# Double-buffering the shared-expert output rows in the tail phase and spreading the load of expert 2 over three steps

A Trainium2 kernel in raw Bass, reviewed for correctness before it was run.

## The reference

~~~python
import math
import jax, jax.numpy as jnp
from jax import lax
import numpy as np
D_MODEL = 1024
BATCH = 1
SEQ = 1024
DEPTH = 1
GRID_W = 64
CTX_LEN = 256
HEAD_DIM = 64
DIFF_HEADS = 4
DIFF_V_DIM = 2 * HEAD_DIM
GQA_HEADS = 8
GQA_KV_HEADS = 2
MIX_WIDTH = DIFF_HEADS * DIFF_V_DIM + GQA_HEADS * HEAD_DIM
IN_SIZES = (DIFF_HEADS * 2 * HEAD_DIM, DIFF_HEADS * 2 * HEAD_DIM, DIFF_HEADS * DIFF_V_DIM,
            GQA_HEADS * HEAD_DIM, GQA_KV_HEADS * HEAD_DIM, GQA_KV_HEADS * HEAD_DIM)
IN_WIDTH = sum(IN_SIZES)
ROPE_THETA = 10000.0
Q_BLOCK = 128
N_EXPERTS = 64
N_GROUPS = 8
TOPK_GROUPS = 4
TOP_K = 8
EXPERT_DIM = 256
SHARED_DIM = 256
ROUTED_SCALE = 2.5
EXPERT_BLOCK = 256
N_MOD = 6
EPS = 1e-6
kernel_name = "hybrid_diffattn_gqa_moe_dit_block"
def rmsnorm(x, g):
    xf = x.astype(jnp.float32)
    y = xf * lax.rsqrt(jnp.mean(xf * xf, axis=-1, keepdims=True) + EPS)
    return (y * g.astype(jnp.float32)).astype(x.dtype)
def modulate(h, shift, scale):
    return h * (1.0 + scale) + shift
def rope_rotate(x, ang):
    q = ang.shape[-1]
    shape = (1, ang.shape[0]) + (1,) * (x.ndim - 3) + (q,)
    cos = jnp.cos(ang).reshape(shape).astype(x.dtype)
    sin = jnp.sin(ang).reshape(shape).astype(x.dtype)
    a, b = x[..., :q], x[..., q:]
    return jnp.concatenate([a * cos - b * sin, a * sin + b * cos], axis=-1)
def rope_2d(x, ang_row, ang_col):
    half = x.shape[-1] // 2
    return jnp.concatenate([rope_rotate(x[..., :half], ang_row),
                            rope_rotate(x[..., half:], ang_col)], axis=-1)
def attend(q, k, v, scale):
    b, s, hq, d = q.shape
    hk, dv = k.shape[2], v.shape[-1]
    g = hq // hk
    nblk = s // Q_BLOCK
    qb = q.reshape(b, nblk, Q_BLOCK, hk, g, d).swapaxes(0, 1)
    def one_block(qi):
        sc = jnp.einsum("bqhgd,bkhd->bhgqk", qi, k, preferred_element_type=jnp.float32) * scale
        p = jax.nn.softmax(sc, axis=-1).astype(v.dtype)
        return jnp.einsum("bhgqk,bkhe->bqhge", p, v)
    o = lax.map(one_block, qb)
    return o.swapaxes(0, 1).reshape(b, s, hq, dv)
def project(h, w_in, q_g, k_g):
    b, L, _ = h.shape
    p = h @ w_in
    offs = [int(o) for o in np.cumsum(IN_SIZES)[:-1]]
    dq, dk, dv, gq, gk, gv = jnp.split(p, offs, axis=-1)
    dq = dq.reshape(b, L, DIFF_HEADS, 2, HEAD_DIM)
    dk = dk.reshape(b, L, DIFF_HEADS, 2, HEAD_DIM)
    dv = dv.reshape(b, L, DIFF_HEADS, DIFF_V_DIM)
    gq = rmsnorm(gq.reshape(b, L, GQA_HEADS, HEAD_DIM), q_g)
    gk = rmsnorm(gk.reshape(b, L, GQA_KV_HEADS, HEAD_DIM), k_g)
    gv = gv.reshape(b, L, GQA_KV_HEADS, HEAD_DIM)
    return dq, dk, dv, gq, gk, gv
def mix_groups(dq, dk, dv, gq, gk, gv, lam, lam_init, subln_g):
    b, L = dq.shape[:2]
    sc = HEAD_DIM ** -0.5
    o1 = attend(dq[:, :, :, 0], dk[:, :, :, 0], dv, sc)
    o2 = attend(dq[:, :, :, 1], dk[:, :, :, 1], dv, sc)
    o_diff = rmsnorm(o1 - lam.astype(o2.dtype) * o2, subln_g) * (1.0 - lam_init)
    o_gqa = attend(gq, gk, gv, sc)
    return jnp.concatenate([o_diff.reshape(b, L, -1), o_gqa.reshape(b, L, -1)], axis=-1)
def swiglu(h, wg, wu, wd):
    return (jax.nn.silu(h @ wg) * (h @ wu)) @ wd
def moe(h, w_router, router_bias, w_eg, w_eu, w_ed, w_sg, w_su, w_sd):
    t, d = h.shape
    s = jax.nn.sigmoid(jnp.dot(h, w_router, preferred_element_type=jnp.float32))
    s_sel = s + router_bias.astype(jnp.float32)
    grp = s_sel.reshape(t, N_GROUPS, N_EXPERTS // N_GROUPS)
    grp_score = lax.top_k(grp, 2)[0].sum(-1)
    _, top_groups = lax.top_k(grp_score, TOPK_GROUPS)
    group_mask = jnp.any(top_groups[..., None] == jnp.arange(N_GROUPS), axis=1)
    expert_mask = jnp.repeat(group_mask, N_EXPERTS // N_GROUPS, axis=1)
    _, idx = lax.top_k(jnp.where(expert_mask, s_sel, -jnp.inf), TOP_K)
    w = jnp.take_along_axis(s, idx, axis=1)
    w = w / jnp.sum(w, axis=-1, keepdims=True) * ROUTED_SCALE
    n = t * TOP_K
    flat_e = idx.reshape(-1)
    flat_tok = jnp.repeat(jnp.arange(t, dtype=jnp.int32), TOP_K)
    flat_w = w.reshape(-1)
    order = jnp.argsort(flat_e)
    se, stok, sw = flat_e[order], flat_tok[order], flat_w[order]
    counts = jnp.bincount(flat_e, length=N_EXPERTS)
    start = jnp.cumsum(counts) - counts
    padded = (counts + EXPERT_BLOCK - 1) // EXPERT_BLOCK * EXPERT_BLOCK
    block_end = jnp.cumsum(padded)
    pstart = block_end - padded
    dest = pstart[se] + (jnp.arange(n) - start[se])
    n_blocks = (n + EXPERT_BLOCK - 1) // EXPERT_BLOCK + N_EXPERTS
    n_pad = n_blocks * EXPERT_BLOCK
    tok_buf = jnp.full((n_pad,), t, jnp.int32).at[dest].set(stok)
    w_buf = jnp.zeros((n_pad,), jnp.float32).at[dest].set(sw)
    block_expert = jnp.minimum(
        jnp.searchsorted(block_end, jnp.arange(n_blocks) * EXPERT_BLOCK, side="right"), N_EXPERTS - 1)
    h_pad = jnp.concatenate([h, jnp.zeros((1, d), h.dtype)], axis=0)
    def run_block(args):
        tok, wt, e = args
        y = swiglu(h_pad[tok], w_eg[e], w_eu[e], w_ed[e])
        return y * wt[:, None].astype(y.dtype)
    y_blocks = lax.map(run_block, (tok_buf.reshape(n_blocks, EXPERT_BLOCK),
                                   w_buf.reshape(n_blocks, EXPERT_BLOCK), block_expert))
    routed = jax.ops.segment_sum(y_blocks.reshape(n_pad, d), tok_buf, num_segments=t + 1)[:t]
    return routed + swiglu(h, w_sg, w_su, w_sd)
def setup_inputs(seed: int = 0) -> dict:
    key = jax.random.key(seed)
    ks = jax.random.split(key, 32)
    f32 = jnp.float32
    def nrm(k, shape, scale):
        return jax.random.normal(k, shape, f32) * scale
    def gain(k, shape):
        return 1.0 + 0.1 * jax.random.normal(k, shape, f32)
    L, D = DEPTH, D_MODEL
    return {
        "x": nrm(ks[0], (BATCH, SEQ, D), 1.0),
        "c": nrm(ks[1], (BATCH, D), 1.0),
        "ctx": nrm(ks[2], (BATCH, CTX_LEN, D), 1.0),
        "c_ctx": nrm(ks[3], (D,), 1.0),
        "w_mod": nrm(ks[4], (L, D, N_MOD * D), D ** -0.5),
        "b_mod": nrm(ks[5], (L, N_MOD * D), 0.02),
        "g_pre_mix": gain(ks[6], (L, D)),
        "g_post_mix": gain(ks[7], (L, D)),
        "w_in": nrm(ks[8], (L, D, IN_WIDTH), D ** -0.5),
        "q_norm_g": gain(ks[9], (L, HEAD_DIM)),
        "k_norm_g": gain(ks[10], (L, HEAD_DIM)),
        "lambda_q1": nrm(ks[11], (L, HEAD_DIM), 0.1),
        "lambda_k1": nrm(ks[12], (L, HEAD_DIM), 0.1),
        "lambda_q2": nrm(ks[13], (L, HEAD_DIM), 0.1),
        "lambda_k2": nrm(ks[14], (L, HEAD_DIM), 0.1),
        "subln_g": gain(ks[15], (L, DIFF_V_DIM)),
        "w_out": nrm(ks[16], (L, MIX_WIDTH, D), MIX_WIDTH ** -0.5),
        "g_pre_ffn": gain(ks[17], (L, D)),
        "g_post_ffn": gain(ks[18], (L, D)),
        "w_router": nrm(ks[19], (L, D, N_EXPERTS), D ** -0.5),
        "router_bias": nrm(ks[20], (L, N_EXPERTS), 0.01),
        "w_exp_gate": nrm(ks[21], (L, N_EXPERTS, D, EXPERT_DIM), D ** -0.5),
        "w_exp_up": nrm(ks[22], (L, N_EXPERTS, D, EXPERT_DIM), D ** -0.5),
        "w_exp_down": nrm(ks[23], (L, N_EXPERTS, EXPERT_DIM, D), EXPERT_DIM ** -0.5),
        "w_sh_gate": nrm(ks[24], (L, D, SHARED_DIM), D ** -0.5),
        "w_sh_up": nrm(ks[25], (L, D, SHARED_DIM), D ** -0.5),
        "w_sh_down": nrm(ks[26], (L, SHARED_DIM, D), SHARED_DIM ** -0.5),
    }
def reference(x, c, ctx, c_ctx, w_mod, b_mod, g_pre_mix, g_post_mix, w_in, q_norm_g, k_norm_g,
              lambda_q1, lambda_k1, lambda_q2, lambda_k2, subln_g, w_out, g_pre_ffn, g_post_ffn,
              w_router, router_bias, w_exp_gate, w_exp_up, w_exp_down, w_sh_gate, w_sh_up, w_sh_down):
    b, s, d = x.shape
    rows = s // GRID_W
    row_ids = jnp.repeat(jnp.arange(rows), GRID_W).astype(jnp.float32)
    col_ids = jnp.tile(jnp.arange(GRID_W), rows).astype(jnp.float32)
    n_freq = HEAD_DIM // 4
    inv_freq = ROPE_THETA ** (-jnp.arange(n_freq, dtype=jnp.float32) / n_freq)
    ang_row = row_ids[:, None] * inv_freq
    ang_col = col_ids[:, None] * inv_freq
    for l in range(DEPTH):
        lam_init = 0.8 - 0.6 * math.exp(-0.3 * l)
        lam = (jnp.exp(jnp.sum(lambda_q1[l].astype(jnp.float32) * lambda_k1[l].astype(jnp.float32)))
               - jnp.exp(jnp.sum(lambda_q2[l].astype(jnp.float32) * lambda_k2[l].astype(jnp.float32)))
               + lam_init)
        mod = jax.nn.silu(c) @ w_mod[l] + b_mod[l]
        mod_c = jax.nn.silu(c_ctx) @ w_mod[l] + b_mod[l]
        sh1, sc1, gt1, sh2, sc2, gt2 = jnp.split(mod[:, None, :], N_MOD, axis=-1)
        csh1, csc1, cgt1, csh2, csc2, cgt2 = jnp.split(mod_c, N_MOD)
        h = modulate(rmsnorm(x, g_pre_mix[l]), sh1, sc1)
        hc = modulate(rmsnorm(ctx, g_pre_mix[l]), csh1, csc1)
        dq, dk, dv, gq, gk, gv = project(h, w_in[l], q_norm_g[l], k_norm_g[l])
        dqc, dkc, dvc, gqc, gkc, gvc = project(hc, w_in[l], q_norm_g[l], k_norm_g[l])
        dq, dk = rope_2d(dq, ang_row, ang_col), rope_2d(dk, ang_row, ang_col)
        gq, gk = rope_2d(gq, ang_row, ang_col), rope_2d(gk, ang_row, ang_col)
        mixed = mix_groups(dq, jnp.concatenate([dkc, dk], axis=1), jnp.concatenate([dvc, dv], axis=1),
                           gq, jnp.concatenate([gkc, gk], axis=1), jnp.concatenate([gvc, gv], axis=1),
                           lam, lam_init, subln_g[l])
        x = x + gt1 * rmsnorm(mixed @ w_out[l], g_post_mix[l])
        h2 = modulate(rmsnorm(x, g_pre_ffn[l]), sh2, sc2)
        y = moe(h2.reshape(b * s, d), w_router[l], router_bias[l], w_exp_gate[l], w_exp_up[l],
                w_exp_down[l], w_sh_gate[l], w_sh_up[l], w_sh_down[l]).reshape(b, s, d)
        x = x + gt2 * rmsnorm(y, g_post_ffn[l])
        if l + 1 < DEPTH:
            mixed_c = mix_groups(dqc, dkc, dvc, gqc, gkc, gvc, lam, lam_init, subln_g[l])
            ctx = ctx + cgt1 * rmsnorm(mixed_c @ w_out[l], g_post_mix[l])
            h2c = modulate(rmsnorm(ctx, g_pre_ffn[l]), csh2, csc2)
            yc = moe(h2c.reshape(-1, d), w_router[l], router_bias[l], w_exp_gate[l], w_exp_up[l],
                     w_exp_down[l], w_sh_gate[l], w_sh_up[l], w_sh_down[l]).reshape(ctx.shape)
            ctx = ctx + cgt2 * rmsnorm(yc, g_post_ffn[l])
    return x
_drawn_inputs = setup_inputs
def setup_inputs(seed=0):
    import zlib
    import numpy as np
    out = dict(_drawn_inputs(seed))
    spreads = {}
    factors = {}
    for name, (base, spread) in spreads.items():
        noise = np.random.default_rng([zlib.crc32(name.encode()), seed]).standard_normal(out[name].shape)
        drawn = base * np.exp(spread * noise) if base else spread * noise
        out[name] = __import__('jax').numpy.asarray(drawn.astype(out[name].dtype))
    for name, factor in factors.items():
        out[name] = (out[name] * factor).astype(out[name].dtype)
    return out
~~~

## The kernel before

This version passed the check below.

Parts that the change does not touch are left out, as marked.

~~~python
import math
from contextlib import ExitStack
import numpy as np
import concourse.bass as bass
from concourse import mybir
F32 = mybir.dt.float32
F32R = mybir.dt.float32r
BF16 = mybir.dt.bfloat16
I32 = mybir.dt.int32
U32 = mybir.dt.uint32
ALU = mybir.AluOpType
ACT = mybir.ActivationFunctionType
AX = mybir.AxisListType
P = 128
D = 1024
KD = D // P
SEQ, CTX = 1024, 256
NT, NC = SEQ // P, CTX // P
KT_N = NT + NC
KEYS = SEQ + CTX
HD = 64
DH, GH, GKV = 4, 8, 2
NP = 8
NH = 2 * NP
QKW = 1664
NHEADS = QKW // HD
VW = 640
INW = 2304
E, FE = 64, 256
NG, TOPG, TOPK = 8, 4, 8
GRID_W = 64
ROUTED_SCALE = 2.5
LAM_INIT = 0.8 - 0.6 * math.exp(-0.3 * 0)
EPS = 1e-6
BIG = 1e30
DIFF_V = 2 * HD
NBLK = SEQ * TOPK // P + E
WS = 5
TABLE = 2 * P
TABW = 160
AHEAD = 6
LAG = 3
SCALE = HD ** -0.5
class Build:
    def __init__(self, nc):
        self.nc = nc
    def sb(self, st, name, shape, dt=F32):
        return st.enter_context(self.nc.sbuf_tensor(name, shape, dt))
    def at(self, name, shape, dt, offset):
        return self.nc.alloc_sbuf_tensor_at(name, shape, dt, offset=self.base + offset)
    def pb(self, st, name, shape, dt=F32):
        return st.enter_context(self.nc.psum_tensor(name, shape, dt))
    def sem(self, st, name):
        return st.enter_context(self.nc.semaphore(name))
# ... lines 55 to 63 left out
def front(b, a, ident, rows, nlam, mhalf, vv, q_d, k_d):
    nc = b.nc
    MC = 512
    EARLY, NM = 4, 6 * D // MC
    RAW, WR = 4, 10
    PRE = WR - KD
    QK = KD // 4
    CH = [(512, 512, "k", 0), (2048, 256, "kv", 8), (1024, 512, "v", 0), (1536, 512, "q", 8), (0, 512, "q", 0)]
    ORDER = list(range(NC, KT_N)) + list(range(NC))
    units = [(c, t) for c in range(len(CH)) for t in ORDER if t >= NC or CH[c][2] != "q"]
    NU = len(units)
# ... lines 75 to 79 left out
    LAG = 2
    GROUPS = [(range(2, 6), 256), (range(6, 10), 768), (range(0, 2), 0)]
    XSLOT = {t: s for s, t in enumerate((2, 3, 4, 5, 6, 7))}
    XSLOT.update({8: 0, 9: 1, 0: 2, 1: 3})
    XORDER = (2, 3, 4, 5, 6, 7, 8, 9, 0, 1)
# ... lines 85 to 104 left out
    MODS = {8 + i: i for i in range(4 * (NM - EARLY))}
    SPREADS = {8 + 4 * i + 5: i for i in range(NM - EARLY)}
    LATER = [(G1, 0), (G1, 1), (B2, 0), (B2, 1), (A2, 0), (A2, 1), (G2, 0), (G2, 1)]
    with ExitStack() as ph:
# ... lines 109 to 285 left out
        def _(act):
# ... lines 287 to 302 left out
            def w_high(c, k):
                m, w = c * KD + k, CH[c][1]
                act.wait_ge(s_raw[m % RAW], (m // RAW + 1) * 16)
                if m >= WR:
# ... lines 307 to 309 left out
                    else:
                        act.wait_ge(s_ch, last_of[c0] + 1)
                act.activation(wH[:, m % WR, 0:w], raw[:, m % RAW, 0:w], ACT.Copy).then_inc(s_wh, 1)
            def h_high(g, k):
                i = turn_no["h", g, k]
# ... lines 315 to 330 left out
            def out_chunk(n):
# ... lines 332 to 336 left out
                if kind == "v":
                    act.wait_ge(s_T, turn_no["h", 2, KD - 1] + 1)
                    act.activation(vv[:, t, 0:512], psC[:, n % 4], ACT.Copy).then_inc(s_che, 1)
                    return
                w = heads[kind] * HD
                if n_turned(n) >= 2:
                    act.wait_ge(s_rope, n_turned(n) - 1)
                if kind == "kv":
                    act.wait_ge(s_T, turn_no["h", 2, KD - 1] + 1)
                    act.activation(vv[:, t, 512:640], psC[:, n % 4, w:w + P], ACT.Copy)
                act.activation(qk[:, n % 2, 0:w], psC[:, n % 4, 0:w], ACT.Copy).then_inc(s_che, 1)
            def load_part(i):
                if i >= 2:
# ... lines 350 to 360 left out
            for n in range(NU + LAG):
# ... lines 362 to 380 left out
                if n in SPREADS and LATER[SPREADS[n]][0] == B2:
                    j = SPREADS[n]
                    r, half = LATER[j]
                    act.wait_ge(s_mt, EARLY + j + 1)
                    act.activation(rows[:, r, half * MC:(half + 1) * MC], psB[:], ACT.Copy).then_inc(s_row, 1)
                if n == 4:
                    load_part(0)
# ... lines 388 to 391 left out
        def _(dve):
# ... lines 393 to 448 left out
            def head_squares(n):
# ... lines 450 to 452 left out
                X = qk[:, n % 2, 0:nh * HD].rearrange("p (h d) -> p h d", d=HD)
                J = t2[:, 0:nh * HD].rearrange("p (h d) -> p h d", d=HD)
                step(nc.vector.scalar_tensor_tensor(J, X, 1.0 / HD, X, ALU.mult, ALU.mult))
                nc.vector.tensor_reduce(hss[:, n % 2, 0, 0:nh], J, AX.X, ALU.add).then_inc(s_hv, 1)
            def rotary(n):
# ... lines 458 to 465 left out
                X = qk[:, n % 2, 0:nh * HD].rearrange("p (h d) -> p h d", d=HD)
# ... lines 467 to 472 left out
                Y = t1[:, n_turned(n) % 2, 0:nh * HD]
# ... lines 474 to 489 left out
            C = psB[:, 0:32].rearrange("p (v k c) -> p v k c", v=2, c=2)
# ... lines 491 to 503 left out
            for n in range(NU + LAG):
# ... lines 505 to 528 left out
                if n in SPREADS and LATER[SPREADS[n]][0] != B2:
                    j = SPREADS[n]
                    r, half = LATER[j]
                    R = rows[:, r, half * MC:(half + 1) * MC]
# ... lines 533 to 614 left out
def attention(b, a, ident, rows, nlam, mhalf, moe, wa, vv, q_d, k_d, o_d, rows_d, slot_d, y2_d):
    nc = b.nc
    mask, total, before, ones, first_row, token = moe
    NKH = 10
    QB = 4
    KEEP = 5
# ... lines 621 to 624 left out
    NU = len(units)
# ... lines 626 to 628 left out
    n_diff = [sum(1 for v in range(u) if units[v][0] == "d") for u in range(NU + 1)]
    n_mix = [sum(4 for v in range(u) if units[v][0] == "d") for u in range(NU + 1)]
    HEADR = 2
    ROW_AT = {"d": {1: 2, 3: 3, 4: 4, 6: 5, 7: 6, 8: 7}, "g": {3: 2, 6: 3}}
    ON_POOL = (0, 1)
# ... lines 634 to 651 left out
    def turn_bank(u, kt):
        alone = "d" in [units[v][0] for v in range(u, min(u + 3, NU))]
        return 1 if alone else kt % 2
    def last_in_bank(u, kt):
        g = u * KT_N + kt
        return next((h for h in (g - 1, g - 2) if h >= 0 and turn_bank(h // KT_N, h % KT_N) == turn_bank(u, kt)), None)
    n_mixp = [sum(len(mixes(v, True)) for v in range(u)) for u in range(NU + 1)]
    n_mixd = [sum(len(mixes(v, False)) for v in range(u)) for u in range(NU + 1)]
    with ExitStack() as ph:
        qh = b.sb(ph, "q_high", [P, 2, 1024], F32R)
# ... lines 662 to 705 left out
        S = psS[:].rearrange("p b n -> p (b n)")
# ... lines 707 to 740 left out
        def _(pool):
            def load_k(hd):
                pool.dma_start(k2[:, hd], k_d[hd].rearrange("e d n -> (e d) n")).then_inc(s_k[hd // 2], 16)
            def load_q(u):
# ... lines 745 to 747 left out
                w, h0, nh, at = (512, 2 * p, 2, t * 512) if kind == "d" else (P, 2 * DH + 4 * p, 4, t * P)
                for part, dst in enumerate((qh, ql)):
                    for r in range(2):
                        pool.dma_start(dst[r * HD:(r + 1) * HD, u % 2, 0:nh * w].rearrange("p (c n) -> p c n", n=w),
                                       q_d[part, h0:h0 + nh, :, at:at + w].rearrange("c d n -> d c n")).then_inc(s_q[u % 2], 16)
            def mix(u, i):
                n = n_mix[u] + i
                m = n_mixp[u] + mixes(u, True).index(i)
                B = pb[:, i % 2]
                A = pr[:, u % 2, i]
# ... lines 758 to 785 left out
        def _(act):
# ... lines 787 to 805 left out
            def out_p(u, kt):
                g = u * KT_N + kt
                act.wait_ge(s_tr, g + 1)
                if g >= KEEP:
                    act.wait_ge(s_pv, g - KEEP + 1)
                act.activation(pd[:, g % KEEP], pT(u, kt), ACT.Copy).then_inc(s_ev, 1)
            def out_o(u):
                act.wait_ge(s_pv, (u + 1) * KT_N)
                if u >= 1:
                    act.wait_ge(s_ob, u)
                act.activation(oT[:], psO[:], ACT.Copy).then_inc(s_oT, 1)
            for r in range(n_rows(0)):
                exp(0, r)
# ... lines 819 to 905 left out
        def _(pe):
# ... lines 907 to 934 left out
            def pv(u, kt):
# ... lines 936 to 945 left out
                else:
                    for half, k in enumerate((kt - 1, kt)):
                        last = nc.tensor.matmul(psO[half * HD:(half + 1) * HD], vv[:, k, 512 + p * HD:512 + (p + 1) * HD],
                                                pd[:, (u * KT_N + k) % KEEP], start=(k < 2), stop=(k >= KT_N - 2))
# ... lines 950 to 963 left out
            LAG = 3
            for u in range(NU):
                at = rows_at(u)
                for kt in range(KT_N):
                    tr(u, kt)
                    if kt == 1 and u >= 1:
                        back(u - 1)
                    if kt >= LAG:
                        pv(u, kt - LAG)
                    if kt in at:
                        qk(u + 1, at[kt])
                for kt in range(KT_N - LAG, KT_N):
                    if u + 2 < NU:
                        if kt == KT_N - LAG:
                            qk(u + 2, 0)
                        if kt == KT_N - 1:
# ... lines 980 to 982 left out
def place(pool, slot_d, p8, token, s_slots, t):
    for k in range(TOPK):
        pool.indirect_dma_start(slot_d, bass.IndirectOffsetOnAxis(ap=p8[:, t % 2, k:k + 1], axis=0), token[:, t:t + 1], None,
                                bounds_check=E * SEQ).then_inc(s_slots[t % 2], 16)
def load_expert(eng, a, ring, s_w, n, parts=range(3)):
    u, s = n % WS, s_w[n % WS]
    gu = ring[:, u, 0:4096].rearrange("p (k n) -> p k n", k=KD)
    for part in parts:
        if part == 0:
# ... lines 992 to 994 left out
        if part == 2:
            eng.dma_start(ring[:, u, 4096:6144].rearrange("p (k n) -> p k n", k=2),
                          a["w_exp_down"][0, n].rearrange("(k p) n -> p k n", p=P)).then_inc(s, 16)
def tail(b, a, ident, rows, mhalf, moe, wa, p8, s_slots, s_w, o_d, x1_d, h2_d, y_d, slot_d, rows_d, out):
    nc = b.nc
    mask, total, before, ones, first_row, token = moe
    NA = wa.shape[1]
    NM = (E - 1) // WS
    G = TABLE // P
    NS = KD // 2
    RING = 8
    K = 1024
    with ExitStack() as ph:
        wH = b.at("w_out_high", [P, KD, D], F32R, 16 * K)
        wL = b.at("w_out_low", [P, KD, D], F32R, 48 * K)
        wb = b.at("w_out_rest", [P, KD - NA, D], F32, 80 * K)
        ot = b.at("o_in", [P, D], F32, 128 * K)
        xr = b.at("x_in", [P, D], F32, 132 * K)
        oH = b.at("oT_high", [P, KD, P], F32R, 136 * K)
        oL = b.at("oT_low", [P, KD, P], F32R, 140 * K)
        x1 = b.at("x1_row", [P, D], F32, 144 * K)
        h2 = b.at("h2_row", [P, D], F32, 148 * K)
        w_g = b.at("w_shared_gu", [P, KD, 2 * FE], F32, 152 * K)
        w_d = b.at("w_shared_down", [P, 2, D], F32, 168 * K)
        hT = b.at("h2T", [P, 4, KD, P], F32, 176 * K)
        aT = b.at("act_T", [P, 2, P], F32, 192 * K)
        ga = b.at("gate_a", [P, FE], F32, 193 * K)
        gb = b.at("gate_b", [P, FE], F32, 194 * K)
        yb = b.at("y_shared", [P, D], F32, 195 * K)
        ew = b.at("expert_weights", [P, NT, E], F32, 200 * K)
        sc = b.at("scores", [P, E], F32, 202 * K)
        g8 = b.at("group_top", [P, NG, 8], F32, 202 * K + 256)
        junk = b.at("square_junk", [P, D], BF16, 12 * K)
        w_r = b.at("w_router_sb", [P, KD, E], F32, 14 * K)
        small = 203 * K + 512
        bias = b.at("router_bias_row", [P, E], F32, small)
        rw = b.at("router_work", [P, 6, E], F32, small + 256)
        r8 = b.at("router_small", [P, 6, 8], F32, small + 1792)
        ms = b.at("mean_squares", [P, 2, 8], F32, small + 1984)
        part = b.at("block_numbers", [P, G], F32, small + 2048)
        step_row = b.at("ring_steps", [P, NM], F32, small + 2080)
        tw = b.at("table_work", [P, 4, E], F32, 9 * K)
        one = b.at("ones_row", [P, E], F32, 10 * K)
        onesb = b.at("ones_bf", [P, P], BF16, 10 * K + 256)
        ci = b.at("count_int", [P, E], I32, 10 * K + 512)
        wide = b.at("block_work", [P, 2, G, E], F32, 10 * K + 768)
        col = b.at("columns", [P, 8, G], F32, 11 * K + 768)
# ... lines 1042 to 1059 left out
        aL = b.at("e_actT_low", [P, 2, P], F32R, 79 * K)
        ring = b.at("w_experts", [P, WS, 6144], F32, 80 * K)
        xtA = b.at("x1_tiles", [P, 6, D], F32, 176 * K)
        xtB = b.at("x1_tiles_last", [P, 2, D], F32, 80 * K)
        g2 = b.at("gain_row", [P, D], F32, 88 * K)
        yB = b.at("y_tiles_last", [P, 2, D], F32, 92 * K)
        yA = b.at("y_tiles", [P, 6, D], F32, 104 * K)
        yo = b.at("y_tiles_odd", [P, NT, D], F32, 128 * K)
        fj = b.at("f_square", [P, 2, D], BF16, 160 * K)
        fm = b.at("f_mean", [P, 3, NT], F32, 164 * K)
        psT = b.pb(ph, "ps_t", [P, 2, 512])
        psY = b.pb(ph, "ps_y", [P, 2, 512])
        psD = b.pb(ph, "ps_d", [P, 2, 512])
        psR = b.pb(ph, "ps_r", [P, 512])
        psG = b.pb(ph, "ps_g", [P, 512])
        S = {n: b.sem(ph, "r_" + n) for n in (
            "weights", "rest", "wH", "wL", "T", "Te", "oL", "proj", "sqP", "rs1", "x1", "sqX", "rs2", "h2", "logit", "expR", "gu",
            "silu", "act", "down", "yout", "routed", "rows", "dve", "pool")}
        s_o = b.sem(ph, "o_loaded")
        s_xr = b.sem(ph, "xr_loaded")
        s_x1s = b.sem(ph, "x1_stored")
        s_h2s = b.sem(ph, "h2_stored")
        s_ys = b.sem(ph, "y_stored")
        s_cst = b.sem(ph, "t_const")
        s_col = b.sem(ph, "t_cols")
        s_pe = b.sem(ph, "t_counts_then_rows")
        s_tab = b.sem(ph, "t_ready")
        X = {n: b.sem(ph, "e_" + n) for n in (
            "xT", "xH", "xL", "wH", "wL", "wused", "gu", "silu", "act", "aTp", "aH", "dh", "dl",
            "dn", "y", "weight", "rows", "target", "landed", "carry", "zeroed", "ended")}
        s_scat = [b.sem(ph, f"e_scattered{u}") for u in range(2)]
        s_gather = [b.sem(ph, f"e_gathered{u}") for u in range(2)]
        s_index = [b.sem(ph, f"e_index_loaded{u}") for u in range(2)]
        s_sum = b.sem(ph, "f_sum")
        s_sq = b.sem(ph, "f_sq")
        s_rs = b.sem(ph, "f_rs")
        s_out = b.sem(ph, "f_out")
        s_st = b.sem(ph, "f_stored")
        block = ph.enter_context(nc.Block())
        NW = 5
        LAST = NT + LAG + 1
        used = [(E - u + WS - 1) // WS * 48 for u in range(WS)]
        s_odd = [(s_o, NT * 16), (s_xr, NT * 16), (s_w[2], used[2]), (s_w[3], used[3])]
        turns = [("o", 0, 0), ("o", 0, 1)]
        for t in range(LAST + 1):
            if 1 <= t <= NT:
                turns += [("h", t - 1, 0), ("h", t - 1, 1)]
            if t + 1 < NT:
                turns += [("o", t + 1, 0), ("o", t + 1, 1)]
            if 0 <= t - 2 - LAG < NT:
                turns += [("a", t - 2 - LAG, 0)]
            if 2 <= t <= NT + 1:
                turns += [("r", t - 2, 0)]
        turn_no = {what: i for i, what in enumerate(turns)}
        copied = [w for w in turns if w[0] != "r"]
        copy_no = {what: i for i, what in enumerate(copied)}
        CHUNKS = [(h, k) for h in range(2) for k in range(0, KD, 2)]
        AHEAD_OF = {1: (0, (0,)), 2: (0, (1,)), 3: (0, (2,)), 4: (1, (0,)), 5: (1, (1,)), 6: (1, (2,))}
        def raw_of(h, k):
            cols = slice(h * 512, (h + 1) * 512)
            return wa[:, k:k + 2, cols] if k < NA else wb[:, k - NA:k - NA + 2, cols]
        def read(eng, c, at, hi):
            return eng.value_load(tab[0:1, c, ds(at, 1)], min_val=0, max_val=hi)
        def blocks(eng, body):
            count = eng.value_load(tab[0:1, 3, E:E + 1], min_val=1, max_val=NBLK // 2)
            with eng.Fori(0, count) as i:
                for u in range(2):
                    body(i, i * 2 + u, u)
            return count
        def y_tile(t):
            return yA[:, t] if t < 6 else yB[:, t - 6]
        def x1_tile(t):
            return xtA[:, t] if t < 6 else xtB[:, t - 6]
        @block.sync
        def _(sp):
            def load_o(t):
                sp.dma_start(ot[:], o_d[t * P:(t + 1) * P, :]).then_inc(s_o, 16)
            def load_x(t):
                sp.dma_start(xr[:], a["tokens"][CTX + t * P:CTX + (t + 1) * P, :]).then_inc(s_xr, 16)
            def landed(n):
                sp.wait_ge(s_w[n % WS], (n // WS + 1) * 48)
                sp.sem_inc(X["landed"], 1)
            def finished(n):
# ... lines 1143 to 1154 left out
            for t in range(LAST + 1):
# ... lines 1156 to 1163 left out
                    sp.dma_start(x1_d[t * P:(t + 1) * P, :], x1[:]).then_inc(s_x1s, 16)
                    if t + 1 < NT:
                        load_x(t + 1)
                    sp.wait_ge(S["h2"], t + 1)
                    sp.dma_start(h2_d[t * P:(t + 1) * P, 0:D], h2[:]).then_inc(s_h2s, 16)
                if t in AHEAD_OF:
                    if t == 1:
                        sp.wait_ge(S["wL"], len(CHUNKS))
                    load_expert(sp, a, ring, s_w, *AHEAD_OF[t])
                if t == NT:
                    sp.dma_start(part[:], a["k_part"]).then_inc(s_cst, 16)
                    sp.dma_start(step_row[:], a["k_steps"].broadcast_to([P, NM])).then_inc(s_cst, 16)
                    landed(0)
                    landed(1)
                if t == NT + 1:
                    sp.wait_ge(s_x1s, NT * 16)
                    sp.wait_ge(s_h2s, NT * 16)
                    sp.wait_ge(S["proj"], NT * 2)
                    load_expert(sp, a, ring, s_w, 2)
                if 0 <= t - 2 - LAG < NT:
                    s = t - 2 - LAG
                    sp.wait_ge(S["yout"], 2 * s + 2)
                    sp.dma_start(y_d[0][s * P:(s + 1) * P, :], yb[:]).then_inc(s_ys, 16)
            landed(2)
            sp.wait_ge(s_ys, NT * 16)
            for n in range(3, WS):
                load_expert(sp, a, ring, s_w, n)
            landed(3)
            sp.wait_ge(s_tab, 1)
            for n in range(WS, E):
                finished(n - WS)
                load_expert(sp, a, ring, s_w, n)
                landed(n - 1)
            finished(E - WS)
            sp.dma_start(xtA[:], x1_d[0:6 * P, :].rearrange("(t p) n -> p t n", p=P)).then_inc(s_w[4], 16)
            landed(E - 1)
            finished(E - WS + 1)
            sp.dma_start(xtB[:], x1_d[6 * P:, :].rearrange("(t p) n -> p t n", p=P)).then_inc(s_w[0], 16)
            sp.dma_start(g2[:], rows_d[:, G2 * D:(G2 + 1) * D].broadcast_to([P, D])).then_inc(s_w[0], 16)
            finished(E - WS + 2)
            sp.wait_ge(X["ended"], 1)
            for h in range(3):
                sp.dma_start(yA[:, 2 * h:2 * h + 2], y_d[0][2 * h * P:(2 * h + 2) * P, :].rearrange("(t p) n -> p t n", p=P)).then_inc(s_w[1], 16)
            sp.dma_start(yB[:], y_d[0][6 * P:NT * P, :].rearrange("(t p) n -> p t n", p=P)).then_inc(s_w[1], 16)
            sp.wait_ge(X["ended"], 2)
            for h in range(4):
                sp.dma_start(yo[:, 2 * h:2 * h + 2], y_d[1][2 * h * P:(2 * h + 2) * P, :].rearrange("(t p) n -> p t n", p=P)).then_inc(s_odd[h][0], 16)
            for t in range(NT):
                sp.wait_ge(s_out, t + 1)
# ... lines 1213 to 1215 left out
        def _(pool):
# ... lines 1217 to 1245 left out
            def body(i, n, u):
# ... lines 1247 to 1253 left out
                pool.sem_inc(X["carry"], 1)
                pool.indirect_dma_start(y_d[u], bass.IndirectOffsetOnAxis(ap=si[u][:, 0:1], axis=0), ye[u][:], None,
                                        bounds_check=SEQ + P - 1, compute_op=ALU.add).then_inc(s_scat[u], 16)
            for u in range(2):
                pool.dma_start(y_d[u][SEQ:SEQ + P, :], a["k_zeros"][0:P, :]).then_inc(s_scat[u], 16)
            for t in range(NT + 2):
                if t < NT:
# ... lines 1261 to 1267 left out
                    pool.wait_ge(S["rows"], t - 1)
                    place(pool, slot_d, p8, token, s_slots, t - 2)
            pool.wait_ge(s_tab, 1)
            for u in range(2):
                pool.wait_ge(s_slots[u], NT // 2 * TOPK * 16)
            index(0, 0)
            index(1, 1)
            pool.wait_ge(X["zeroed"], 2)
            pool.wait_ge(s_h2s, NT * 16)
            pool.wait_ge(S["rest"], (NT + 1) * 16)
            gather(0, 0, 0, True)
            gather(1, 0, 1, True)
            for n in range(2, 6):
                if n >= 4:
                    pool.wait_ge(s_index[n % 2], n // 2 * 16)
                index(n, n % 2)
            gather(2, 1, 0)
            gather(3, 1, 1)
            pool.wait_ge(s_ys, NT * 16)
            count = blocks(pool, body)
            for u in range(2):
                pool.wait_ge(s_scat[u], count * 16 + 16)
                pool.sem_inc(X["ended"], 1)
            for u in range(2):
                pool.wait_ge(s_gather[u], count * 16 + 32)
                pool.wait_ge(s_index[u], count * 16 + 48)
            for t in range(NT):
                pool.wait_ge(s_sq, t + 1)
                nc.gpsimd.tensor_tensor(fm[:, 1, t:t + 1], fm[:, 0, t:t + 1], mhalf[:, 16:17], ALU.add).then_inc(s_rs, 1)
                pool.wait_ge(s_rs, 2 * t + 1)
                nc.gpsimd.tensor_tensor(fm[:, 2, t:t + 1], fm[:, 1, t:t + 1], mhalf[:, 0:1], ALU.pow).then_inc(s_rs, 1)
        @block.scalar
        def _(act):
            def high(i):
                h, k = CHUNKS[i]
                if k >= NA:
                    act.wait_ge(S["rest"], 16)
                act.activation(wH[:, k:k + 2, h * 512:(h + 1) * 512], raw_of(h, k), ACT.Copy).then_inc(S["wH"], 1)
            def out_T(what, dst, w=4):
                n = turn_no[what]
                act.wait_ge(S["T"], n + 1)
                act.activation(dst, psT[:, n % 2, 0:w * P].rearrange("p (k n) -> p k n", n=P), ACT.Copy).then_inc(S["Te"], 1)
            def out_o(t):
                for g in range(2):
                    if t >= 1:
                        act.wait_ge(S["proj"], 2 * t)
                    out_T(("o", t, g), oH[:, 4 * g:4 * g + 4])
            def out_h(t):
                for g in range(2):
                    if t >= 4:
                        act.wait_ge(S["gu"], t - 3)
                    out_T(("h", t, g), hT[:, t % 4, 4 * g:4 * g + 4])
            def squares(t, h):
                act.wait_ge(S["proj"], 2 * t + h + 1)
                act.activation(junk[:, h * 512:(h + 1) * 512], psY[:, h], ACT.Square, scale=D ** -0.5,
                               accum_out=ms[:, t % 2, h:h + 1]).then_inc(S["sqP"], 1)
            def square_x(t):
                act.wait_ge(S["sqP"], 2 * t + 2)
                act.wait_ge(S["x1"], t + 1)
                act.activation(junk[:], x1[:], ACT.Square, scale=D ** -0.5, accum_out=ms[:, t % 2, 5:6]).then_inc(S["sqX"], 1)
                act.wait_ge(S["sqX"], t + 1)
            def exp_router(t):
                act.wait_ge(S["logit"], t + 1)
                act.activation(sc[:], psR[:, 0:E], ACT.Exp, scale=-1.0).then_inc(S["expR"], 1)
            def shared_silu(t):
                act.wait_ge(S["gu"], t + 1)
                act.activation(gb[:], psG[:, 0:FE], ACT.Silu).then_inc(S["silu"], 1)
            def y_out(t):
                for h in range(2):
                    act.wait_ge(S["down"], 2 * t + h + 1)
                    if t >= 1:
                        act.wait_ge(s_ys, t * 16)
                    act.activation(yb[:, h * 512:(h + 1) * 512], psD[:, h], ACT.Copy).then_inc(S["yout"], 1)
            def slot_of(n):
                return read(act, 2, n, WS - 1)
            def w_high(n, slot, js, head=False):
                act.wait_ge(X["landed"], read(act, 0, n, E - 1) + 1)
                for j in js:
                    if not head and j < NS - 1:
                        act.wait_ge(X["wused"], n * (NS - 1) + (j + 2 - NS))
                    if not head and j == NS - 1:
                        act.wait_ge(X["gu"], n)
                    act.activation(eH[:, 2 * j:2 * j + 2].rearrange("p k n -> p (k n)"),
                                   ring[:, ds(slot, 1), 1024 * j:1024 * j + 1024].rearrange("p o n -> p (o n)"),
                                   ACT.Copy).then_inc(X["wH"], 1)
            def x_high(n, head=False):
                for g in range(2):
                    act.wait_ge(X["xT"], n * 2 + (g + 1))
                    if not head:
                        act.wait_ge(X["gu"], n)
                    act.activation(xH[:, 4 * g:4 * g + 4], psY[:, g].rearrange("p (k n) -> p k n", n=P), ACT.Copy).then_inc(X["xH"], 1)
            def silu(n):
                act.wait_ge(X["gu"], n + 1)
                act.activation(gbe[:], psR[:, 0:FE], ACT.Silu).then_inc(X["silu"], 1)
            def a_high(n):
                act.wait_ge(X["aTp"], n + 1)
                act.activation(aH[:], psG[:, 0:2 * P].rearrange("p (k n) -> p k n", n=P), ACT.Copy).then_inc(X["aH"], 1)
            def down_high(n, slot):
                act.wait_ge(X["dn"], n * 2 + 1)
                act.activation(dh[:].rearrange("p k n -> p (k n)"), ring[:, ds(slot, 1), 4096:6144].rearrange("p o n -> p (o n)"),
                               ACT.Copy).then_inc(X["dh"], 1)
            def body(i, n, u):
                a_high(n)
# ... lines 1371 to 1377 left out
                for h in range(2):
                    act.wait_ge(X["dn"], n * 2 + (2 + h))
                    act.activation(ye[u][:, h * 512:(h + 1) * 512], psD[:, h], ACT.Copy).then_inc(X["y"], 1)
            high(0)
            high(1)
# ... lines 1383 to 1385 left out
            for t in range(LAST + 1):
                s = t - 2 - LAG
                if 2 <= t <= NT + 1:
                    exp_router(t - 2)
# ... lines 1390 to 1398 left out
                    x_high(0, True)
                if 0 <= s < NT:
                    out_T(("a", s, 0), aT[:], 2)
                if t < NT:
                    squares(t, 1)
                if 0 <= s < NT:
                    y_out(s)
                if t < NT:
                    square_x(t)
                if t == LAST - 2:
                    act.wait_ge(s_tab, 1)
                    w_high(0, slot_of(0), range(NS), True)
            act.sem_inc(X["y"], 2)
            slot = slot_of(1)
            w_high(1, slot, range(0, NS - 1))
            silu(0)
            x_high(1)
            w_high(1, slot, range(NS - 1, NS))
            blocks(act, body)
            for t in range(NT):
                act.wait_ge(s_sum, t + 1)
                if t >= 2:
                    act.wait_ge(s_sq, t - 1)
                act.activation(fj[:, t % 2], y_tile(t), ACT.Square, scale=D ** -0.5, accum_out=fm[:, 0, t:t + 1]).then_inc(s_sq, 1)
        @block.vector
        def _(dve):
            step = chain(dve, S["dve"])
            def low(i):
                h, k = CHUNKS[i]
                dve.wait_ge(S["wH"], i + 1)
                nc.vector.tensor_tensor(wL[:, k:k + 2, h * 512:(h + 1) * 512], raw_of(h, k),
                                        wH[:, k:k + 2, h * 512:(h + 1) * 512].bitcast(F32), ALU.subtract).then_inc(S["wL"], 1)
            def low_o(t):
                for g in range(2):
                    dve.wait_ge(S["Te"], copy_no["o", t, g] + 1)
                    nc.vector.tensor_tensor(oL[:, 4 * g:4 * g + 4], psT[:, turn_no["o", t, g] % 2].rearrange("p (k n) -> p k n", n=P),
                                            oH[:, 4 * g:4 * g + 4].bitcast(F32), ALU.subtract).then_inc(S["oL"], 1)
# ... lines 1436 to 1445 left out
            def modulated(t):
# ... lines 1447 to 1453 left out
                H = h2[:].rearrange("p (k q) -> p q k", k=KD)
# ... lines 1455 to 1491 left out
            def slots(t):
                dve.wait_ge(S["T"], turn_no["r", t, 0] + 1)
                R = psT[:, turn_no["r", t, 0] % 2, 0:E]
# ... lines 1495 to 1503 left out
            def table_columns():
# ... lines 1505 to 1513 left out
                step(nc.vector.tensor_scalar_add(last[:, 0:1], cum[:, E - 1:E], -1.0))
                step(nc.vector.tensor_scalar(scol, part[:], last[:, 0:1], None, ALU.min))
                step(nc.vector.tensor_tensor(cmp, wide_of(cum), scol.unsqueeze(2).broadcast_to([P, G, E]), ALU.is_le))
                step(nc.vector.tensor_tensor(t0, cmp, wide_of(nb), ALU.mult))
                step(nc.vector.reduce_sum(ex, cmp, AX.X))
                step(nc.vector.reduce_sum(st, t0, AX.X))
                step(nc.vector.tensor_tensor(st, part[:], st, ALU.subtract))
                step(nc.vector.tensor_scalar(r0, st, float(P), float(SEQ), ALU.mult, ALU.min))
                step(nc.vector.tensor_scalar_add(r0, r0, 1.0))
                step(nc.vector.scalar_tensor_tensor(base, ex, float(SEQ), r0, ALU.mult, ALU.add))
# ... lines 1524 to 1537 left out
            def w_low(n, slot, js):
                for j in js:
                    dve.wait_ge(X["wH"], n * NS + (j + 1))
                    nc.vector.tensor_tensor(eL[:, 2 * j:2 * j + 2].rearrange("p k n -> p (k n)"),
                                            ring[:, ds(slot, 1), 1024 * j:1024 * j + 1024].rearrange("p o n -> p (o n)"),
                                            eH[:, 2 * j:2 * j + 2].rearrange("p k n -> p (k n)").bitcast(F32),
                                            ALU.subtract).then_inc(X["wL"], 1)
# ... lines 1545 to 1561 left out
            def down_low(n, slot):
                dve.wait_ge(X["dh"], n + 1)
                nc.vector.tensor_tensor(dl[:].rearrange("p k n -> p (k n)"), ring[:, ds(slot, 1), 4096:6144].rearrange("p o n -> p (o n)"),
                                        dh[:].rearrange("p k n -> p (k n)").bitcast(F32), ALU.subtract).then_inc(X["dl"], 1)
            def body(i, n, u):
# ... lines 1567 to 1580 left out
            for t in range(LAST + 1):
                s = t - 2 - LAG
                if 2 <= t <= NT + 1:
                    route(t - 2)
                if 0 <= s < NT:
                    shared_act(s)
                if t + 1 < NT:
                    dve.wait_ge(S["proj"], 2 * t + 2)
                    low_o(t + 1)
                if t < NT:
# ... lines 1591 to 1614 left out
            def joined(t):
                if t == 0:
                    dve.wait_ge(s_w[1], used[1] + 64)
                if t % 2 == 0:
                    sem, at = s_odd[t // 2]
# ... lines 1620 to 1622 left out
            joined(1)
            dve.wait_ge(s_w[0], used[0] + 32)
            dve.wait_ge(s_w[4], used[4] + 16)
            for t in range(NT):
                if t + 2 < NT:
# ... lines 1628 to 1632 left out
        def _(pe):
# ... lines 1634 to 1654 left out
            def turn_h(t):
                pe.wait_ge(S["h2"], t + 1)
                t8("h", t, h2)
            def proj(t, h):
                pe.wait_ge(S["oL"], 2 * t + 2)
                if t >= 1:
                    pe.wait_ge(S["x1"], t)
                for k in range(KD):
                    if t == 0 and k % 2 == 0:
                        pe.wait_ge(S["wL"], CHUNKS.index((h, k)) + 1)
                    cols = slice(h * 512, (h + 1) * 512)
                    for j, (A, W) in enumerate(((oH, wH[:, k, cols]), (oH, wL[:, k, cols]), (oL, wH[:, k, cols]))):
                        last = nc.tensor.matmul(psY[:, h], A[:, k], W, start=(k + j == 0), stop=(k == KD - 1 and j == 2))
                last.then_inc(S["proj"], 1)
            def logits(t):
                pe.wait_ge(S["Te"], copy_no["h", t, 1] + 1)
# ... lines 1671 to 1690 left out
            def shared_down(t):
                pe.wait_ge(S["Te"], copy_no["a", t, 0] + 1)
                if t >= 1:
                    pe.wait_ge(S["yout"], 2 * t)
                for h in range(2):
                    for k in range(2):
                        last = nc.tensor.matmul(psD[:, h], aT[:, k], w_d[:, k, h * 512:(h + 1) * 512], start=(k == 0), stop=(k == 1))
                    last.then_inc(S["down"], 1)
            def rank(t):
# ... lines 1700 to 1702 left out
                R = psT[:, n % 2, 0:E]
# ... lines 1704 to 1738 left out
            def down(n):
                pe.wait_ge(X["dl"], n + 1)
                pe.wait_ge(X["y"], n * 2 + 2)
                for h in range(2):
                    for j, (A, W) in enumerate(((aH, dh), (aH, dl), (aL, dh))):
                        for k in range(2):
                            last = nc.tensor.matmul(psD[:, h], A[:, k], W[:, k, h * 512:(h + 1) * 512],
                                                    start=(j + k == 0), stop=(j + k == 3))
                    last.then_inc(X["dn"], 1)
# ... lines 1748 to 1758 left out
            for t in range(LAST + 1):
                s = t - 2 - LAG
                if t < NT:
                    proj(t, 0)
                if 1 <= t <= NT:
                    turn_h(t - 1)
                if t < NT:
                    proj(t, 1)
                if t + 1 < NT:
                    turn_o(t + 1)
# ... lines 1769 to 1791 left out
def program(nc, a, out):
    b = Build(nc)
    q_d = nc.dram_tensor("q_scratch", [2, 2 * NP, HD, SEQ], F32).ap()
    k_d = nc.dram_tensor("k_scratch", [10, 2, HD, KEYS], F32).ap()
    o_d = nc.dram_tensor("o_scratch", [SEQ, D], F32).ap()
    x1_d = nc.dram_tensor("x1_scratch", [SEQ, D], F32).ap()
    h2_d = nc.dram_tensor("h2_scratch", [SEQ, D + E], F32).ap()
    y_d = [nc.dram_tensor(f"y_scratch{u}", [SEQ + P, D], F32).ap() for u in range(2)]
    rows_d = nc.dram_tensor("rows_scratch", [1, 4 * D], F32).ap()
    slot_d = nc.dram_tensor("slot_scratch", [E * SEQ + 2 * P, 1], U32).ap()
    with ExitStack() as top:
# ... lines 1803 to 1812 left out
        with ExitStack() as kv:
# ... lines 1814 to 1816 left out
            K = 1024
# ... lines 1818 to 1822 left out
def rope_table():
# ... lines 1824 to 1826 left out
    col = np.tile(np.arange(GRID_W), SEQ // GRID_W).astype(np.float32)[:, None] * inv
# ... lines 1828 to 1832 left out
def kernel(**inputs):
# ... lines 1834 to 1851 left out
    for name, v in host.items():
        v = np.ascontiguousarray(v)
        arrays[f"in_{name}"] = v
        a[name] = nc.dram_tensor(f"in_{name}", v.shape, mybir.dt.from_np(v.dtype), kind="ExternalInput").ap()
    out = nc.dram_tensor("out", (1, SEQ, D), F32, kind="ExternalOutput").ap()
# ... lines 1857 to 1860 left out
~~~

## The change

The shared-expert result was staged in one SBUF row buffer, so each tile's copy out of PSUM waited for the previous tile's store to DRAM. The change adds a second buffer inside the region of `w_out_low`, used once the output projections have finished, and gives each buffer its own store semaphore. The load of expert 2 is issued one part per step, behind that step's store, so that it does not delay the store.

~~~diff
--- before.py
+++ after.py
@@ -1019,9 +1019,9 @@
         hT = b.at("h2T", [P, 4, KD, P], F32, 176 * K)
         aT = b.at("act_T", [P, 2, P], F32, 192 * K)
         ga = b.at("gate_a", [P, FE], F32, 193 * K)
         gb = b.at("gate_b", [P, FE], F32, 194 * K)
-        yb = b.at("y_shared", [P, D], F32, 195 * K)
+        yb = [b.at(f"y_shared{u}", [P, D], F32, at) for u, at in enumerate((195 * K, 72 * K))]
         ew = b.at("expert_weights", [P, NT, E], F32, 200 * K)
         sc = b.at("scores", [P, E], F32, 202 * K)
         g8 = b.at("group_top", [P, NG, 8], F32, 202 * K + 256)
         junk = b.at("square_junk", [P, D], BF16, 12 * K)
@@ -1078,9 +1078,9 @@
         s_o = b.sem(ph, "o_loaded")
         s_xr = b.sem(ph, "xr_loaded")
         s_x1s = b.sem(ph, "x1_stored")
         s_h2s = b.sem(ph, "h2_stored")
-        s_ys = b.sem(ph, "y_stored")
+        s_ys = [b.sem(ph, f"y_stored{u}") for u in range(2)]
         s_cst = b.sem(ph, "t_const")
         s_col = b.sem(ph, "t_cols")
         s_pe = b.sem(ph, "t_counts_then_rows")
         s_tab = b.sem(ph, "t_ready")
@@ -1114,8 +1114,11 @@
         copied = [w for w in turns if w[0] != "r"]
         copy_no = {what: i for i, what in enumerate(copied)}
         CHUNKS = [(h, k) for h in range(2) for k in range(0, KD, 2)]
         AHEAD_OF = {1: (0, (0,)), 2: (0, (1,)), 3: (0, (2,)), 4: (1, (0,)), 5: (1, (1,)), 6: (1, (2,))}
+        BUFFER = [0, 0, 0, 1, 0, 1, 0, 1]
+        def stores(s, u):
+            return sum(16 for v in range(s) if BUFFER[v] == u)
         def raw_of(h, k):
             cols = slice(h * 512, (h + 1) * 512)
             return wa[:, k:k + 2, cols] if k < NA else wb[:, k - NA:k - NA + 2, cols]
         def read(eng, c, at, hi):
@@ -1178,15 +1181,17 @@
                 if t == NT + 1:
                     sp.wait_ge(s_x1s, NT * 16)
                     sp.wait_ge(s_h2s, NT * 16)
                     sp.wait_ge(S["proj"], NT * 2)
-                    load_expert(sp, a, ring, s_w, 2)
                 if 0 <= t - 2 - LAG < NT:
                     s = t - 2 - LAG
                     sp.wait_ge(S["yout"], 2 * s + 2)
-                    sp.dma_start(y_d[0][s * P:(s + 1) * P, :], yb[:]).then_inc(s_ys, 16)
+                    sp.dma_start(y_d[0][s * P:(s + 1) * P, :], yb[BUFFER[s]][:]).then_inc(s_ys[BUFFER[s]], 16)
+                if NT + 1 <= t <= NT + 3:
+                    load_expert(sp, a, ring, s_w, 2, (t - NT - 1,))
             landed(2)
-            sp.wait_ge(s_ys, NT * 16)
+            for u in range(2):
+                sp.wait_ge(s_ys[u], stores(NT, u))
             for n in range(3, WS):
                 load_expert(sp, a, ring, s_w, n)
             landed(3)
             sp.wait_ge(s_tab, 1)
@@ -1282,9 +1287,10 @@
                     pool.wait_ge(s_index[n % 2], n // 2 * 16)
                 index(n, n % 2)
             gather(2, 1, 0)
             gather(3, 1, 1)
-            pool.wait_ge(s_ys, NT * 16)
+            for u in range(2):
+                pool.wait_ge(s_ys[u], stores(NT, u))
             count = blocks(pool, body)
             for u in range(2):
                 pool.wait_ge(s_scat[u], count * 16 + 16)
                 pool.sem_inc(X["ended"], 1)
@@ -1332,13 +1338,15 @@
             def shared_silu(t):
                 act.wait_ge(S["gu"], t + 1)
                 act.activation(gb[:], psG[:, 0:FE], ACT.Silu).then_inc(S["silu"], 1)
             def y_out(t):
+                u = BUFFER[t]
+                act.wait_ge(S["proj"], 2 * min(t + 2 + LAG, NT))
+                if stores(t, u):
+                    act.wait_ge(s_ys[u], stores(t, u))
                 for h in range(2):
                     act.wait_ge(S["down"], 2 * t + h + 1)
-                    if t >= 1:
-                        act.wait_ge(s_ys, t * 16)
-                    act.activation(yb[:, h * 512:(h + 1) * 512], psD[:, h], ACT.Copy).then_inc(S["yout"], 1)
+                    act.activation(yb[u][:, h * 512:(h + 1) * 512], psD[:, h], ACT.Copy).then_inc(S["yout"], 1)
             def slot_of(n):
                 return read(act, 2, n, WS - 1)
             def w_high(n, slot, js, head=False):
                 act.wait_ge(X["landed"], read(act, 0, n, E - 1) + 1)
@@ -1413,8 +1421,9 @@
             w_high(1, slot, range(0, NS - 1))
             silu(0)
             x_high(1)
             w_high(1, slot, range(NS - 1, NS))
+            act.wait_ge(s_ys[1], stores(NT, 1))
             blocks(act, body)
             for t in range(NT):
                 act.wait_ge(s_sum, t + 1)
                 if t >= 2:
~~~

## The check

The check is the build for the chip, then a run in the instruction-level simulator with its race detector on. The run must end, and the outputs must be finite and agree with the reference within bounds. The ways it can end:

A. it passes
B. a data race: two accesses to the same memory (SBUF, PSUM or DRAM) that nothing orders, a PSUM bank conflict among them
C. a semaphore race: a wait that different increments can meet, or an increment or clear that is not ordered with a wait and can change what the wait sees
D. deadlock or hang: instructions wait on each other for ever, whether the build finds the cycle, the simulator stops, or the run times out
E. NaN or inf turns up in an output or on the way
F. wrong values: finite, but they differ from the reference by more than the check allows
G. a read of memory that was never written or still holds another tile's data, or an access out of bounds
H. the build refuses the kernel: no space, an operand or instruction that the hardware rules do not allow, or a check of the builder such as low-precision accumulation
I. the chip stops the program with an error

## The review, before the run

**The new buffer's address.** `w_out_low` is 32 KiB at 48K, so 72K to 76K is exactly `wL[:, 6, :]`. VectorE writes it in `low` and PE reads it in every `proj(t, h)` through t = 7. `BUFFER = [0, 0, 0, 1, 0, 1, 0, 1]` first uses buffer 1 at tile 3. There `y_out` waits `S["proj"] >= 2 * min(3 + 2 + 3, 8) = 16`, which is all 16 projection groups. The increment sits on each group's last matmul, and matmuls complete in order (the Trainium skill, "TensorE: Matmul & The Clock Gate"). The write over `wL` is therefore ordered.

For tiles 0 to 2 the wait is 10, 12 and 14. At trip t = s + 5, ACT has already passed `squares(t, 1)`, which needs 2t + 2, so this wait cannot block.

**The later owner of 72K.** This place deserves the least trust, because the declarations between `columns` and `e_actT_low` are not shown. Tile 7 is staged in buffer 1 at trip 12, when the expert head has already begun: `w_high(0, ..., True)` runs at trip 10. If 72K held `eH`, `eL`, `xH`, `xL` or a gather target, it would be a race.

Sizes help to place it. The expert tensors are `eH` and `eL` at 16 KiB each, `dh` and `dl` at 8, `xH` and `xL` at 4, two `ye` at 4, two gate rows (the second inferred) at 1, and `aH` and `aL` at 1. They total 68 KiB, which would exactly fill 12K to 80K if they lay side by side up to `aL` at 79K. Natural orders put `ye[1]` or part of `dl` at 72K.

Both are first written inside `body`. ACT passes `act.wait_ge(s_ys[1], stores(NT, 1))`, value 48, before `blocks(act, body)`. ACT itself writes `ye`, and `dl` waits on `X["dh"]`, which ACT raises only later. The added wait is in the right place for such an owner.

**Store semaphores.** Buffer 0 carries tiles 0, 1, 2, 4 and 6, so it ends at 80. Buffer 1 carries 3, 5 and 7, so it ends at 48.
- `y_out` waits for every earlier store from its own buffer: 0, 16, 32, 48, 64 for buffer 0 and 0, 16, 32 for buffer 1.
- The next store from a buffer is issued only after `S["yout"] >= 2 * s + 2`, which follows that wait. Each semaphore has at most one DMA in flight, so no partial count from another transfer can satisfy a wait. The Trainium skill's "DMA: Bandwidth & Descriptors" warns of exactly that case.

**End of the staging phase.** SP waits 80 and 48 before loading experts 3 and 4. Slot 4 covers 176K to 200K and so holds buffer 0 at 195K. Pool waits for both before its accumulating scatters into `y_d[0]`. ACT no longer observes tile 6's store, but nothing that ACT writes afterwards depends on it.

**Expert 2 in three parts.** Trips 9, 10 and 11 pass parts 0, 1 and 2. `LAST` is 8 + 3 + 1 = 12, so all three run, and `landed(2)` finds 48. Slot 2 covers 128K to 152K, from `o_in` to `h2_row`. The guards on `s_x1s`, `s_h2s` and `S["proj"]` stay at trip 9 ahead of part 0. PE's last read of `h2`, in `turn_h(7)`, precedes `shared_down(3)`, whose output SP awaited at trip 8. The load is later than before, so it is no less ordered.

**Deadlock.** At trip 10, ACT waits `s_tab` only after `y_out(5)`, so SP's `S["yout"]` wait at that trip can be met. The head needs experts 0 or 1 landed, and both are published at trip 8. ACT's last new wait depends on store 7, which needs only `y_out(7)`, already issued. No cycle appears.

**PSUM and numerics.** `shared_down` still waits `S["yout"] >= 2 * t` before reusing `psD`. The copies, dtypes and DRAM rows are unchanged, and each buffer is fully written in two halves before its store.

**Build.** There is one more semaphore, distinct tensor names, and overlapping fixed placement of the kind the kernel already uses. All visible uses of `yb` and `s_ys` are converted.

Chances: A 82%, B 10%, C 1%, D 2%, E 1%, F 2%, G 1%, H 1%, I 0%.

Forecast: A

## The result

The version passed the check. It also gave the right result on a Trainium2 chip.

## An earlier try

An earlier version of this change failed with a data race:

~~~text
RaceCondition: Single-core race (core 0)
WRITE(e_y1_8797) without proper synchronization with prior op READ(y_shared1_8761) that updates y_stored1 to 48, but this WRITE only waited on y_stored1 >= 32. The prior op is SDMA packets on HWDGE queue of SP (qSPDynamicHW) engines 0,1,2,3,4,5,6,7,8,9,10,11,12,13,14,15 (#271 on engine 0).
Prior Instruction I-8925 :  SP DMACopy wait:S[r_yout]>=16 out=[dt.float32@y_scratch0_set+917504:[[1024, 128], [1, 1024]]] in=[dt.float32@y_shared1_8761_set:[[1024, 128], [1, 1024]]] queue=qSPDynamicHW mode=Copy oob_is_err=True cce_op=AluOpType.bypass single_packet=False ant_dge_precooked=True  update:S[y_stored1]+=16
Current Instruction I-11438 : ACT Activation wait:S[e_dn]>=R[Activation_tmp_11435] out=[dt.float32@e_y1_8797_set:[[1024, 128], [1, 512]]] in=[dt.float32@ps_d_set:[[1024, 128], [1, 512]], 0, 1, 0] func=ActivationFunctionType.Copy  update:S[e_y]++1
~~~

From that version to this one:

~~~diff
--- before.py
+++ after.py
@@ -1416,18 +1416,19 @@
                 if t == LAST - 2:
                     act.wait_ge(s_tab, 1)
                     w_high(0, slot_of(0), range(NS), True)
             act.sem_inc(X["y"], 2)
             slot = slot_of(1)
             w_high(1, slot, range(0, NS - 1))
             silu(0)
             x_high(1)
             w_high(1, slot, range(NS - 1, NS))
+            act.wait_ge(s_ys[1], stores(NT, 1))
             blocks(act, body)
             for t in range(NT):
                 act.wait_ge(s_sum, t + 1)
                 if t >= 2:
                     act.wait_ge(s_sq, t - 1)
                 act.activation(fj[:, t % 2], y_tile(t), ACT.Square, scale=D ** -0.5, accum_out=fm[:, 0, t:t + 1]).then_inc(s_sq, 1)
         @block.vector
         def _(dve):
             step = chain(dve, S["dve"])
~~~

## Why

The riskiest place was the late owner of the second buffer's bytes, and the earlier try decides it. The race report pairs ACT's write of `e_y1_8797`, fed from `ps_d`, with the store that reads `y_shared1_8761`. So the expert output `ye[1]` shares bytes with the buffer placed at `72 * K`.

The numbers match the code. The store's offset is 917504 = 7 × 128 × 1024, which is tile 7, and it waits for `r_yout` at 16 = 2 × 7 + 2. `BUFFER` puts tiles 3, 5 and 7 in buffer 1, so that store brings `y_stored1` to 48. ACT's last wait on it was in `y_out(7)`, where `stores(7, 1)` is 32. That wait protects tile 7's overwrite of tile 5, and says nothing about tile 7's own store.

Waits elsewhere did not help. SP and Pool both wait for the final counts, but Pool issues `gather(0, 0, 0, True)` to `gather(3, 1, 1)` before its wait. The first blocks could therefore reach ACT without passing through it.

The repair is the only difference between the two versions: `act.wait_ge(s_ys[1], stores(NT, 1))` before `blocks(act, body)`. `stores(8, 1)` is 48, and ACT's writes of `ye` inside `body` follow it in program order. It cannot block for ever. In code order ACT raises `S["yout"]` to 16 in `y_out(7)`, SP issues the store on that count, and in the printed code nothing that SP waits for before that store comes after ACT's new wait.

The first use of the buffer is ordered too. `72 * K` is `wL[:, 6]`, since each `k` takes 4 KiB from 48K, and PE reads it up to `proj(7, 1)`. Tile 3 is the first in buffer 1, at trip 8. ACT has by then waited for `S["proj"]` at 16 twice: in `squares(7, 1)` at trip 7, and in `y_out(3)`, where `min(3 + 2 + 3, 8)` is 8. With `BUFFER[1] = 1`, tile 1 would be staged at trip 6 with only 14 counted, while tile 7's projections still had to read `wL` (not run).

Reuse within a buffer holds because `y_out` waits for every earlier store of the same buffer before it writes. Stores from different buffers may overlap in time, but they count on different semaphores. With one shared semaphore and a wait for less than the total of the stores issued, increments of one buffer's store could stand in for the other's (not run).

In DRAM, Pool's accumulating scatters into `y_d[0]` follow waits for 80 and 48. With Pool waiting only for `s_ys[0]`, tile 7 would be ordered at best through ACT's added wait, which precedes its writes of the `ye` rows that the scatters read (not run).

Expert 2's three parts go out at trips 9, 10 and 11. `LAST` is 12, so all three are issued, and `landed(2)` finds 48. The guards on `s_x1s`, `s_h2s` and `S["proj"]` still precede part 0, and each part is now behind that trip's store.

By the printed code the `S["proj"]` wait in `y_out` adds no order on ACT, since `squares` has already waited for at least that count in program order; a version without it was not run. The evidence does not show that the change saves time. The address of `ye[1]` is not printed; the report proves only the overlap.

## On a chip

The result states that this version was also right on a Trainium2 chip, so correctness there was seen for that run. What stays open is other inputs, other DMA timing, and whether the second buffer and the split load save time; no timing is shown.

## The review in hindsight

The forecast was right. The deciding step asked who owns 72K after the staging ends. The declarations were not visible, so the review added up the expert tensors and concluded "Natural orders put `ye[1]` or part of `dl` at 72K". It then matched that owner to ACT's added wait for 48. The earlier try's report names exactly `e_y1`, and the added wait is the only line that differs.

The step on `wL` at tile 3 is right: the wait in `y_out` orders the write. `squares(7, 1)` at trip 7 had already made ACT wait for 16, so the order does not rest on that line alone.

One step was looser: "The head needs experts 0 or 1 landed" was stated without support. `w_high` waits on `read(act, 0, n, E - 1) + 1`, a value from the table, and `landed(2)` comes only after SP's loop. A table value above 1 at trip 10 would hold ACT before `y_out(6)` and `y_out(7)`, both of which SP awaits before `landed(2)` (not run). The old version places `landed(2)` after the loop as well, so this is no effect of the change.

## What to carry to other kernels

When a staging buffer moves into memory that another phase owns, find both neighbours: the last accesses before it, on every engine, and the first writes after it. The wait that allows a buffer's last refill covers the store before it, not the last store; the next owner's first write must be ordered behind the last store, here by the final count, 48 and not 32. A wait for that count on another engine helps only if the next writer's work depends on it. Give each in-flight buffer its own DMA semaphore, as the Trainium skill's "DMA: Bandwidth & Descriptors" advises.
